# A change to a kernel

A Trainium2 kernel in raw Bass. Each change is traced through the code before it is run; then its result is given, and at the end why.

## The inputs

From the reference program:

~~~python
D_MODEL = 1024
BATCH = 1
SEQ = 2048
DEPTH = 1
MIX_WIDTH = D_MODEL
GROUP_WIDTH = MIX_WIDTH // 4
ATTN_HEADS = 4
ATTN_QK_DIM = GROUP_WIDTH // ATTN_HEADS // 2
ATTN_V_DIM = 2 * ATTN_QK_DIM
Q_BLOCK = 128
CONF_KERNEL = 31
SHORT_KERNEL = 3
POOL_WINDOWS = (2, 4, 8, 16)
POOL_GROUPS = len(POOL_WINDOWS)
POOL_GROUP_DIM = GROUP_WIDTH // POOL_GROUPS
D_FF = 4 * D_MODEL
EPS = 1e-6
N_MOD = 6
A_QK = ATTN_HEADS * 2 * ATTN_QK_DIM
A_V = ATTN_HEADS * ATTN_V_DIM
B_IN = 2 * GROUP_WIDTH
C_IN = 3 * GROUP_WIDTH
D_IN = GROUP_WIDTH
IN_WIDTH = 2 * A_QK + A_V + B_IN + C_IN + D_IN
IN_SPLITS = (A_QK, 2 * A_QK, 2 * A_QK + A_V, 2 * A_QK + A_V + B_IN, 2 * A_QK + A_V + B_IN + C_IN)
kernel_name = 'hybrid_parallel_headgroup_adaln_trunk'
_drawn_inputs = setup_inputs
def setup_inputs(seed: int = 0) -> dict:
    key = jax.random.key(seed)
    ks = jax.random.split(key, 24)
    f32 = jnp.float32
    nrm = lambda k, shape, sd: jax.random.normal(k, shape, f32) * sd
    L = DEPTH
    return {
        'x': nrm(ks[0], (BATCH, SEQ, D_MODEL), 1.0),
        'c': nrm(ks[1], (BATCH, D_MODEL), 1.0),
        'w_ada': nrm(ks[2], (L, D_MODEL, N_MOD * D_MODEL), D_MODEL ** -0.5),
        'b_ada': nrm(ks[3], (L, N_MOD * D_MODEL), 0.02),
        'norm1_g': 1.0 + nrm(ks[4], (L, D_MODEL), 0.02),
        'norm2_g': 1.0 + nrm(ks[5], (L, D_MODEL), 0.02),
        'w_in': nrm(ks[6], (L, D_MODEL, IN_WIDTH), D_MODEL ** -0.5),
        'w_out': nrm(ks[7], (L, MIX_WIDTH, D_MODEL), MIX_WIDTH ** -0.5),
        'q_norm_g': 1.0 + nrm(ks[8], (L, ATTN_QK_DIM), 0.02),
        'k_norm_g': 1.0 + nrm(ks[9], (L, ATTN_QK_DIM), 0.02),
        'lam_params': nrm(ks[10], (L, 4, ATTN_QK_DIM), 0.1),
        'attn_sub_g': 1.0 + nrm(ks[11], (L, ATTN_V_DIM), 0.02),
        'conf_dw_w': nrm(ks[12], (L, CONF_KERNEL, GROUP_WIDTH), CONF_KERNEL ** -0.5),
        'conf_dw_b': nrm(ks[13], (L, GROUP_WIDTH), 0.02),
        'conf_ln_g': 1.0 + nrm(ks[14], (L, GROUP_WIDTH), 0.02),
        'conf_ln_b': nrm(ks[15], (L, GROUP_WIDTH), 0.02),
        'short_conv_w': nrm(ks[16], (L, SHORT_KERNEL, GROUP_WIDTH), SHORT_KERNEL ** -0.5),
        'pool_w': nrm(ks[17], (L, POOL_GROUPS, POOL_GROUP_DIM, POOL_GROUP_DIM), POOL_GROUP_DIM ** -0.5),
        'pool_scale': 1.0 + nrm(ks[18], (L, GROUP_WIDTH), 0.1),
        'w_ff1': nrm(ks[19], (L, D_MODEL, D_FF), D_MODEL ** -0.5),
        'w_ff2': nrm(ks[20], (L, D_FF, D_MODEL), D_FF ** -0.5),
    }
def setup_inputs(seed=0):
    import zlib
    import numpy as np
    out = dict(_drawn_inputs(seed))
    spreads = {}
    factors = {'norm1_g': 3.268,
     'norm2_g': 14.17,
     'q_norm_g': 23.894,
     'k_norm_g': 22.683,
     'lam_params': 8.0,
     'attn_sub_g': 64.0,
     'conf_dw_b': 64.0,
     'conf_ln_g': 64.0,
     'conf_ln_b': 64.0,
     'pool_scale': 8.0}
    for name, (base, spread) in spreads.items():
        noise = np.random.default_rng([zlib.crc32(name.encode()), seed]).standard_normal(out[name].shape)
        drawn = base * np.exp(spread * noise) if base else spread * noise
        out[name] = __import__('jax').numpy.asarray(drawn.astype(out[name].dtype))
    for name, factor in factors.items():
        out[name] = (out[name] * factor).astype(out[name].dtype)
    return out
~~~

## The kernel

This version passes the check below. Parts that the changes do not touch are left out, as marked.

~~~python
from contextlib import ExitStack
import concourse.bass as bass
from concourse import mybir
F32 = mybir.dt.float32
F32R = mybir.dt.float32r
ALU = mybir.AluOpType
ACT = mybir.ActivationFunctionType
AX = mybir.AxisListType
P = 128
SEQ = 2048
D = 1024
DC = D // P
NT = SEQ // P
HALF = SEQ // 2
HT = HALF // P
BLK = 512
NB = HALF // BLK
GW = 256
GC = GW // P
D_FF = 4 * D
HEADS, QKD, VD = 4, 32, 64
MAPS = 2 * HEADS
SCALE = QKD ** -0.5
# ... lines 24 to 29 left out
Q0, K0, V0, VAL0, GATE0, BG0, CG0, XC0, UD0 = range(0, 9 * GW, GW)
# ... lines 31 to 33 left out
ITEM = DC * GW
KC_OUT = 4
FG = D_FF // GW
# ... lines 37 to 53 left out
UNITS = NT * HEADS
STEPS = UNITS + 7
def fills_of(u):
    out = [("stack", u // HEADS + 1, u % HEADS)] if u // HEADS + 1 < NT else []
    out += [("ln", 1, s) for s in (0, 1) if u == 2 + 2 * s]
    return out + [("att", j, f) for j in range(NT // 4) for f in range(GC) if u == 16 * j + 21 + f]
# ... lines 60 to 63 left out
def splits_at(u):
    return [(n, a) for n in range(1, NT) for a in range(2) if u == max(0, 4 * n - 6 + 2 * a)]
# ... lines 66 to 68 left out
def at_groups(u):
    n = u // HEADS + 1
    return [(k0, min(4, n - k0)) for k0 in range(0, n, 4)]
# ... lines 72 to 78 left out
def trunk(nc, x, c, w_ada, b_ada, norm1_g, norm2_g, w_in, w_out, q_norm_g, k_norm_g, lam_params,
# ... lines 80 to 82 left out
    with ctx:
        KB = 1024
        base = 16512
        def sb(name, kb, shape, dt=F32):
            return nc.alloc_sbuf_tensor_at("sb_" + name, shape, dt, offset=base + int(kb * KB))
        def sem(name):
            return ctx.enter_context(nc.semaphore(name))
        qkv_d = nc.dram_tensor("qkv_scratch", (SEQ, 3 * GW), F32).ap()
        mix_d = nc.dram_tensor("mix_scratch", (D, SEQ), F32).ap()
        ident = sb("ident", 0, [P, P])
# ... lines 93 to 98 left out
        gain_qk = sb("gain_qk", 3.75, [P, 2, QKD])
        gain_sub = sb("gain_sub", 4, [P, VD])
        lam_in = sb("lam_in", 4.25, [P, 4, QKD])
        small = sb("small", 4.75, [P, 96])
        silu_c = sb("silu_c", 5.125, [P, DC])
        gain1 = sb("gain1", 5.1875, [P, DC])
        shift1 = sb("shift1", 5.25, [P, DC])
        gain2 = sb("gain2", 5.3125, [P, DC])
        shift2 = sb("shift2", 5.375, [P, DC])
# ... lines 108 to 111 left out
        diag_sum = sb("diag_sum", 5.8125, [P, 2 * DC])
        eps_col, lam_neg = small[:, 0:1], small[:, 1:2]
        gate_row = sb("gate_row", 6, [P, 2, D])
        h_hi = sb("h_hi", 14, [P, DC, HALF], F32R)
        h_lo = sb("h_lo", 46, [P, DC, HALF], F32R)
# ... lines 117 to 121 left out
        h_tmp = sb("h_tmp", 150, [P, DC, P])
        conf = sb("conf", 154, [P, GC, TAPS - 1 + HALF])
        halo2 = sb("halo2", 162.25, [P, GC, 2])
        x_in = [sb(f"x_in{s}", 162.5 + 4 * s, [P, D]) for s in range(2)]
        prod = sb("prod", 170.5, [P, GC, 2 + HALF])
        pool_in = sb("pool_in", 170.5, [P, GC, HALF])
        ln_sq = [sb(f"ln_sq{h}", k, [P, GC, BLK]) for h, k in enumerate((170.5, 142))]
        ln_sig = [sb(f"ln_sig{h}", k, [P, BLK]) for h, k in enumerate((174.5, 146))]
        ln_rs = [sb(f"ln_rs{h}", k, [P, BLK]) for h, k in enumerate((176.5, 148))]
        stage = [sb(f"stage{s}", 179 + 2 * s, [P, BLK]) for s in range(2)]
        ud = sb("ud", 183, [P, GC, POOL_HALO + BLK])
        win_a = sb("win_a", 187.25, [P, POOL_HALO + BLK])
        win_b = sb("win_b", 189.5, [P, POOL_HALO + BLK])
        ada = sb("ada", 191.75, [P, 2 * D])
        qk_sq = sb("qk_sq", 199.75, [P, BLK])
        qkv_out = [sb(f"qkv_out{s}", 201.75 + 2 * s, [P, BLK]) for s in range(2)]
        ada_first = [sb(f"ada_first{s}", k, [P, 2 * D]) for s, k in enumerate((126, 134, 154, 171))]
        table1 = sb("table1", 183, [R_END1, P])
        table2 = sb("table2", 183.5, [R_END2, P])
        k_stack = sb("k_stack", 14, [P, MAPS, SEQ], F32R)
        scores = [sb(f"scores{s}", 94 + 16 * s, [P, 2, SEQ]) for s in range(3)]
        att = sb("att", 150, [P, NT, GW])
        v_sb = sb("v_sb", 166, [P, NT, GW])
        q_stack = [sb(f"q_stack{s}", 182 + 4 * s, [P, MAPS, P], F32R) for s in range(2)]
        q_split = sb("q_split", 190, [P, MAPS, 4, QKD], F32R)
        k_split = sb("k_split", 194, [P, MAPS, 4, QKD], F32R)
        qk_in = [sb(f"qk_in{s}", 198 + 2 * s, [P, 2, GW]) for s in range(2)]
        a_t = [sb(f"a_t{s}", 202 + 2 * s, [P, BLK]) for s in range(2)]
        att_sq = sb("att_sq", 78, [P, 4, GW])
        att_t = [sb(f"att_t{s}", 82 + 4 * s, [P, GC, BLK]) for s in range(2)]
        bst = sb("bst", 90, [P, 3, 24])
        inv_s = sb("inv_s", 90.5, [P, 4])
        ams = sb("ams", 91, [P, 48])
        x_new = sb("x_new", 150, [P, HT, D])
        u_hi = sb("u_hi", 182, [P, 2, HALF], F32R)
        u_lo = sb("u_lo", 190, [P, 2, HALF], F32R)
        mix_in = [sb(f"mix_in{s}", 182 + 4 * s, [P, DC, P]) for s in range(2)]
        mix_early = [sb(f"mix_early{s}", 198 + 4 * s, [P, DC, P]) for s in range(2)]
        w_raw_x = [sb(f"w_raw_x{s}", 166 + 8 * s, [P, ITEM]) for s in range(2)]
        wo_gated = sb("wo_gated", 194, [P, BLK])
        relu_t = [sb(f"relu_t{s}", 198 + 2 * s, [P, BLK]) for s in range(4)]
        xn2 = sb("xn2", 198, [P, D])
        h_tmp2 = sb("h_tmp2", 202, [P, DC, P])
        psum = ctx.enter_context(nc.psum_tensor("ps", [P, 8, BLK], F32))
        ps_t = psum[:, 0:2, :].rearrange("p a b -> p (a b)").rearrange("p (k t) -> p k t", t=P)
        tab_ld, bc_ld, dve_chain, act_chain, pool_chain = [sem(n) for n in (
            "tab_ld", "bc_ld", "dve_chain", "act_chain", "pool_chain")]
        const_ready, tab_t, tab_col, sigc_ready, siluc_ready = [sem(n) for n in (
            "const_ready", "tab_t", "tab_col", "sigc_ready", "siluc_ready")]
        ada0_ld = [sem(f"ada0_ld{s}") for s in range(4)]
        ada0_used, mod1_mm, mod1_ready = sem("ada0_used"), sem("mod1_mm"), sem("mod1_ready")
        ada_ld, ada_used = sem("ada_ld"), sem("ada_used")
# ... lines 174 to 181 left out
        proj_ready = sem("proj_ready")
        qsq_ready, qss_ready, qrms_ready, qn_ready = [sem(n) for n in (
            "qsq_ready", "qss_ready", "qrms_ready", "qn_ready")]
        qkv_ready, qkv_st = sem("qkv_ready"), [sem(f"qkv_st{s}") for s in range(2)]
# ... lines 186 to 192 left out
        qk_ld, v_ld = [sem("qk_ld0"), sem("qk_ld1")], sem("v_ld")
        split_hi, split_lo, x_fill, x_read = [sem(n) for n in ("split_hi", "split_lo", "x_fill", "x_read")]
# ... lines 195 to 208 left out
        OUTS = projections()
        OUT_NO = {o: n for n, o in enumerate(OUTS)}
# ... lines 211 to 214 left out
        def prob(u, m, c0, n):
            s = u % 3
            if u // HEADS < NT // 2:
                return scores[s][:, 0, m * HALF + c0:m * HALF + c0 + n]
            return scores[s][:, m, c0:c0 + n]
        def ln_bank(h, b, s):
            return psum[:, 7, :] if (h, b) == (1, 1) else bank(OUT_NO["ln", h, b, s])
        def ln_summed(h, b, s):
            return (x_fill, FILL_NO["ln", 1, s] + 1) if (h, b) == (1, 1) else (proj_ready, OUT_NO["ln", h, b, s] + 1)
# ... lines 224 to 227 left out
        def released(o):
            kind, h, a, b = OUTS[o]
            if kind == "qk":
                return qn_ready, h * HT + a + 1
            if kind == "v":
                return v_ready, h * HT // 2 + a // 2 + 1
            if kind == "ln":
                return ln_read(h, a, b)
            n = chan_no(h, a, b)
            if kind in ("gate", "cg"):
                return gated_ready, n + h * NB * GC + (NB * GC if kind == "cg" else 0) + 1
            return {"ud": ud_ready, "pool": poolout_ready, "val": conf_ready, "xc": prod_ready,
                    "bg": short_ready}[kind], n + 1
# ... lines 241 to 247 left out
        qkv_v = qkv_d.rearrange("(t p) d -> p t d", p=P)
        mix_v = mix_d.rearrange("(k p) t -> p k t", p=P)
        def used(w):
# ... lines 251 to 255 left out
            return proj_ready, OUT_NO[last] + 1
# ... lines 257 to 270 left out
        def heads_tails(a):
            if a == 0:
                return q_split[:, :, 0:2, :], q_split[:, :, 2:4, :]
            return k_split[:, :, 0:4:2, :], k_split[:, :, 1:4:2, :]
# ... lines 275 to 286 left out
        def by_k8(a):
            return a.rearrange("p (k n) -> p k n", k=DC)
# ... lines 289 to 294 left out
        def _(sp):
# ... lines 296 to 315 left out
            def load_w_in(w):
# ... lines 317 to 319 left out
                sp.dma_start(by_k8(w_raw[:, :]), w_in_v[:, :, c0:c0 + GW]).then_inc(w_ld, 16)
            for k in range(DC):
# ... lines 322 to 334 left out
            def load_ada(h, k):
                if h * DC + k:
                    sp.wait_ge(ada_used, h * DC + k)
                gate0, norm0 = (2 + 3 * h) * D, (3 + h) * D
                sp.dma_start(ada[:, 0:D], w_ada_v[:, k, gate0:gate0 + D]).then_inc(ada_ld, 16)
                sp.dma_start(ada[:, D:2 * D], w_ada_v[:, k, norm0:norm0 + D]).then_inc(ada_ld, 16)
            def store_qk(n):
                sp.wait_ge(qk_ready, n + 1)
                s = slot_of_qk(n)
                sp.dma_start(qkv_v[:, n, 0:2 * GW], qkv_out[s][:, :]).then_inc(qkv_st[s], 16)
            def store_v(h, t):
                s = slot_of_v(h, t)
                sp.wait_ge(v_ready, h * HT // 2 + t // 2 + 1)
                sp.dma_start(qkv_v[:, h * HT + t:h * HT + t + 2, 2 * GW:3 * GW],
                             qkv_out[s][:, :].rearrange("p (t d) -> p t d", t=2)).then_inc(qkv_st[s], 16)
            def store_mixer(h, chunk, ready):
                for b in range(NB):
                    for cc in range(GC):
                        n = chan_no(h, cc, b)
                        t0 = h * HALF + b * BLK
                        sp.wait_ge(ready, n + 1)
                        sp.dma_start(mix_v[:, chunk + cc, t0:t0 + BLK], stage[n % 2][:, :]).then_inc(stage_st[n % 2], 16)
            def store_ln(h, b):
# ... lines 358 to 363 stand in the diff
                    store_v(n // HT, n % HT - 1)
            load_w_in(1)
            for h in range(2):
                w0 = h * NI
                for t in range(HT):
                    n = h * HT + t
                    if t == 0:
                        load_w_in(w0 + 2)
                    if n + 2 < NT:
                        load_x(n + 2)
                    if t >= 2:
                        store_turn(n - 2)
                    if t == 2:
                        load_w_in(w0 + 3)
                    if t == 3:
                        load_ada(h, 0)
                store_turn(h * HT + HT - 2)
                load_w_in(w0 + 4)
                store_turn(h * HT + HT - 1)
                load_ada(h, 1)
                load_w_in(w0 + 5)
                load_w_in(w0 + 6)
                load_ada(h, 2)
                load_ada(h, 3)
                if h:
                    store_ln(0, 0)
                load_w_in(w0 + 7)
                load_ada(h, 4)
                if h:
                    store_ln(0, 1)
                load_w_in(w0 + 8)
                load_ada(h, 5)
                if h == 0:
                    load_w_in(NI)
                load_ada(h, 6)
                store_mixer(h, 6, poolout_ready)
# ... lines 400 to 409 stand in the diff
            sp.wait_ge(h_ready, NT)
            def load_w_out(hc, i):
                w = 2 * NI + hc * C_ITEMS + i
                raw = wo_raw(hc, i)
                if raw is w_raw:
                    raw_free(w if hc or i == 0 else w - 2)
                sp.dma_start(by_k2(raw[:, :]), w_out_v[:, 2 * i:2 * i + 2, :]).then_inc(wo_loaded(hc, i)[0], 16)
            def load_mix(n):
# ... lines 418 to 434 stand in the diff
            def store_att(j):
                sp.wait_ge(x_read, FILL_NO["att", j, 1] + 1)
                sp.dma_start(mix_v[:, 0:2, j * BLK:(j + 1) * BLK], att_t[j % 2][:, :, :]).then_inc(attt_st[j % 2], 16)
            for j in range(NT // 4 - 1):
                store_att(j)
            for s in range(2):
                sp.wait_ge(attt_st[s], 16)
                sp.wait_ge(ln_st[s], 32)
            sp.wait_ge(sc_mm, SC_NO[UNITS])
            for n in (0, 1):
                load_mix(n)
            sp.wait_ge(pv_mm, AT_NO[UNITS])
            load_w_out(0, 1)
            load_w_out(0, 2)
            store_att(NT // 4 - 1)
            load_w_out(0, 3)
            for hc in range(2):
                w0 = 2 * NI + hc * C_ITEMS
                if hc:
                    for s in range(2):
# ... lines 455 to 475 left out
                def load_ff(g):
                    w = 2 * g + (w0 + KC_OUT)
                    raw_free(w)
                    sp.dma_start(by_k8(w_raw[:, :]), w_ff1_v[:, :, bass.ds(g * GW, GW)]).then_inc(w_ld, 16)
# ... lines 480 to 488 left out
            sp.wait_ge(out_st, 16 * NT)
        @block.gpsimd
        def _(pool):
# ... lines 492 to 497 left out
            link(pool.memset(ident[:, :], 0.0))
            pool.affine_select(out=ident[:, :], in_=ident[:, :], compare_op=ALU.not_equal, fill=1.0,
# ... lines 500 to 503 left out
            pool.memset(ones_mean[:, :], 1.0 / GW)
            pool.memset(eps_col, EPS).then_inc(const_ready, 1)
            def norm_gain(n):
                pool.wait_ge(qn_ready, n + 1)
                v = qkv_out[slot_of_qk(n)][:, :].rearrange("p (a m d) -> p a m d", a=2, d=QKD)
                if n == 0:
                    pool.wait_ge(bc_ld, 16 * BROADCASTS)
                pool.tensor_tensor(out=v[:, 0], in0=v[:, 0], op=ALU.mult,
                                   in1=gain_qk[:, 0:1, :].to_broadcast([P, MAPS, QKD]))
                pool.tensor_tensor(out=v[:, 1], in0=v[:, 1], op=ALU.mult,
                                   in1=gain_qk[:, 1:2, :].to_broadcast([P, MAPS, QKD])).then_inc(qk_ready, 1)
# ... lines 515 to 542 left out
            def split_tail(n, a):
                pool.wait_ge(split_hi, 2 * n + a + 1)
                hi, lo = heads_tails(a)
                src = qk_in[n % 2][:, a, :].rearrange("p (m o d) -> p m o d", o=1, d=QKD).to_broadcast([P, MAPS, 2, QKD])
                pool.tensor_tensor(out=lo, in0=src, in1=f32(hi), op=ALU.subtract).then_inc(split_lo, 1)
# ... lines 548 to 560 left out
        def _(act):
# ... lines 562 to 573 left out
            def modulate(n, tmp, gain, shift):
# ... lines 575 to 577 left out
                for k in range(DC):
# ... lines 579 to 585 left out
            A(ident_r[:, :], ident[:, :], ACT.Copy)
# ... lines 587 to 602 left out
            def qk_square(n):
                o = OUT_NO["qk", n // HT, n % HT, 0]
                act.wait_ge(proj_ready, o + 1)
# ... lines 606 to 611 left out
                A(small[:, 48:64], small[:, 32:48], ACT.Sqrt, bias=eps_col, scale=1.0 / QKD).then_inc(qrms_ready, 1)
# ... lines 613 to 629 left out
            def each_block(kind, h, evacuate, middle=lambda: None):
                for b in range(NB):
                    if b:
                        middle()
                    for cc in range(GC):
                        o = OUT_NO[kind, h, cc, b]
                        act.wait_ge(proj_ready, o + 1)
# ... lines 637 to 649 left out
            def copy_v(h, t):
                o, s = OUT_NO["v", h, t, 0], slot_of_v(h, t)
                act.wait_ge(proj_ready, o + 1)
                if stores_before_v(h, t):
                    act.wait_ge(qkv_st[s], 16 * stores_before_v(h, t))
                A(qkv_out[s][:, :], bank(o), ACT.Copy).then_inc(v_ready, 1)
            for h in range(2):
                w0 = h * NI
                for t in range(HT):
# ... lines 659 to 662 left out
                    if n + 2 < NT:
# ... lines 664 to 679 left out
                each_block("gate", h, to_gated(ACT.Sigmoid), (lambda: ln_root(0, 0)) if h else (lambda: None))
                w_in_head(w0 + 6)
                if h:
                    ln_silu(0, 0)
                    ln_square(0, 1)
                    ln_root(0, 1)
                    ln_silu(0, 1)
                w_in_head(w0 + 7)
                each_block("ud", h, to_ud)
                w_in_head(w0 + 8)
                act.wait_ge(conf_ready, NB * GC * (h + 1))
                each_block("cg", h, to_gated(ACT.Copy))
                each_block("pool", h, to_pool_stage)
                if h == 0:
                    w_in_head(NI)
                    w_in_head(NI + 1)
                    modulate(HT, h_tmp, gain1, shift1)
                    act.wait_ge(*used(NI - 1))
                    h_head(HT, h_tmp)
                else:
# ... lines 700 to 706 stand in the diff
                    act.wait_ge(qk_ld[n % 2], 16 * (n // 2 + 1))
                if n:
                    act.wait_ge(x_fill, FILL_NO["stack", n - 1, 2 * a + 1] + 1)
                src = qk_in[n % 2][:, a, :].rearrange("p (m o d) -> p m o d", o=1, d=QKD).to_broadcast([P, MAPS, 2, QKD])
                A(hi, src, ACT.Copy).then_inc(split_hi, 1)
            def read_fill(x):
                kind, i, f = FILLS[x]
                if kind == "ln":
                    if f:
                        ln_root(1, 1)
                    return
                act.wait_ge(x_fill, x + 1)
                if kind == "stack":
                    m0, src = 4 * (f % 2), psum[:, 7, :].rearrange("p (m t) -> p m t", m=4)
                    dst = q_stack[i % 2][:, m0:m0 + 4, :] if f < 2 else k_stack[:, m0:m0 + 4, i * P:(i + 1) * P]
                else:
                    if i >= 2 and f == 0:
                        act.wait_ge(attt_st[i % 2], 16)
                    src, dst = psum[:, 7, :], att_t[i % 2][:, f, :]
                A(dst, src, ACT.Copy).then_inc(x_read, 1)
            def exps(u):
                i, s = u // HEADS, u % 3
                n = (i + 1) * P
                act.wait_ge(max_ready, u + 1)
                for m in range(2):
                    A(prob(u, m, 0, n), prob(u, m, 0, n), ACT.Exp, scale=SCALE, bias=bst[:, s, 10 + m:11 + m],
                      accum_out=bst[:, s, 12 + m:13 + m]).then_inc(exp_done, 1)
            def read_at(u, part):
                if not 0 <= u < UNITS:
                    return
                for g, (k0, nk) in list(enumerate(at_groups(u)))[part]:
                    gn = AT_NO[u] + g
                    act.wait_ge(at_mm, gn + 1)
                    if gn >= 2:
                        act.wait_ge(pv_mm, gn - 1)
                    A(a_t[gn % 2][:, 0:nk * P], psum[:, 4 + gn % 2, 0:nk * P], ACT.Copy).then_inc(at_ready, 1)
            def wo_head(hc, i, before):
                w_head(2 * NI + hc * C_ITEMS + i, wo_slot(hc, i), wo_loaded(hc, i), before, wo_raw(hc, i))
            def mix_head(n):
                act.wait_ge(mix_ld[n % 2], 16 * (n // 2 + 1))
                t = n % HT
# ... lines 748 to 753 stand in the diff
                for n, a in splits_at(u):
                    split_head(n, a)
                if u == 3:
                    ln_square(1, 1)
                if u == 6:
                    ln_silu(1, 1)
                for x in fills_at(u):
                    read_fill(x)
                read_at(u - 2, slice(0, 2))
                if 0 <= u - 1 < UNITS:
                    exps(u - 1)
                read_at(u - 2, slice(2, 4))
                j = (u - 19) // 16
                if j >= 0 and u == 16 * j + 19:
                    act.wait_ge(ams_ready, j + 1)
                    A(ams[:, 16:32], ams[:, 0:16], ACT.Sqrt, bias=eps_col, scale=1.0 / VD).then_inc(arms_ready, 1)
                if u == UNITS + 1:
                    act.wait_ge(sc_mm, SC_NO[UNITS])
                    mix_head(0)
# ... lines 773 to 775 left out
            for hc in range(2):
# ... lines 777 to 790 left out
                for t in range(HT):
                    n = NT + n0 + t
# ... lines 793 to 809 left out
                rms_root(NT + n0 + HT - 1)
                modulate(NT + n0 + HT - 1, h_tmp2, gain2, shift2)
                h_head(NT + n0 + HT - 1, h_tmp2)
                ff2_head(0, 0, True)
                act.wait_ge(h_ready, NT + n0 + HT)
# ... lines 815 to 849 left out
        def _(dve):
# ... lines 851 to 880 left out
            def w_in_tail(w):
                w_tail(w, w % 3)
# ... lines 883 to 886 left out
            def columns(rows, n, tmp):
                blocks = tmp.rearrange("p (m c) -> p m c", c=P)
                link(V.tensor_tensor(out=blocks, in0=rows.rearrange("p a n -> p (a n)").rearrange("p (m c) -> p m c", c=P),
                                     in1=ident[:, :].rearrange("p (o c) -> p o c", o=1).to_broadcast([P, n, P]), op=ALU.mult))
                link(V.tensor_reduce(out=diag_sum[:, 0:n], in_=blocks, axis=AX.X, op=ALU.add))
            groups = [(cc, slice(64 * s, 64 * s + 64), 2 << (2 * cc + s)) for cc in range(GC) for s in range(2)]
            for cc, part, win in groups:
                V.memset(inv_win[part, cc:cc + 1], 1.0 / win)
                ins = V.memset(inv_first[part, cc, :], 1.0 / win)
            link(ins)
            for cc, part, win in groups:
                for t in range(win - 1):
                    V.memset(inv_first[part, cc, t:t + 1], 1.0 / (t + 1))
            dve.wait_ge(sigc_ready, 1)
            V.tensor_tensor(out=silu_c[:, :], in0=silu_c[:, :], in1=col1[:, R_C:R_B], op=ALU.mult).then_inc(siluc_ready, 1)
            dve.wait_ge(bc_ld, 16 * BROADCASTS)
            pairs = small[:, 32:96].rearrange("p (a d) -> p a d", d=QKD)
            link(V.tensor_tensor(out=pairs, in0=lam_in[:, 0:4:2, :], in1=lam_in[:, 1:4:2, :], op=ALU.mult))
            V.tensor_reduce(out=small[:, 4:6], in_=pairs, axis=AX.X, op=ALU.add).then_inc(lam_sums, 1)
            dve.wait_ge(lam_exp, 1)
            V.scalar_tensor_tensor(out=lam_neg, in0=small[:, 7:8], scalar=-LAM_INIT, in1=small[:, 6:7],
                                   op0=ALU.add, op1=ALU.subtract)
            V.tensor_scalar(gain_sub[:, :], gain_sub[:, :], 1.0 - LAM_INIT, None, ALU.mult)
            for n in range(2):
                dve.wait_ge(x_ld[n], 16)
# ... lines 912 to 918 stand in the diff
            link(V.tensor_tensor(out=gain1[:, :], in0=diag_sum[:, DC:2 * DC], in1=col1[:, R_B + 8:R_B + 16], op=ALU.add))
            V.scalar_tensor_tensor(out=gain1[:, :], in0=gain1[:, :], scalar=1.0, in1=col1[:, R_N1:R_N2],
                                   op0=ALU.add, op1=ALU.mult).then_inc(mod1_ready, 1)
            V.memset(conf[:, :, 0:TAPS - 1], 0.0)
# ... lines 923 to 928 stand in the diff
                                axis=AX.X, op=ALU.add).then_inc(qss_ready, 1)
            def qk_normalise(n):
                s = slot_of_qk(n)
                dve.wait_ge(qrms_ready, n + 1)
                link(V.reciprocal(small[:, 64:80], small[:, 48:64]))
                if stores_before_qk(n):
                    dve.wait_ge(qkv_st[s], 16 * stores_before_qk(n))
                r = small[:, 64:80].rearrange("p (a o) -> p a o", o=1).to_broadcast([P, 2 * MAPS, QKD])
                V.tensor_tensor(out=qkv_out[s][:, :].rearrange("p (a d) -> p a d", d=QKD),
                                in0=bank(OUT_NO["qk", n // HT, n % HT, 0]).rearrange("p (a d) -> p a d", d=QKD),
                                in1=r, op=ALU.mult).then_inc(qn_ready, 1)
            def conv_taps(h):
                for b in range(NB):
                    marks = []
                    dve.wait_ge(conf_ready, NB * GC * h + GC * (b + 1))
                    for j in range(TAPS):
                        for cc in range(GC):
                            w = col2[:, R_DWW + GC * j + cc:R_DWW + GC * j + cc + 1]
                            src, dst = conf[:, cc, b * BLK + j:b * BLK + j + BLK], acc[:, cc, b * BLK:(b + 1) * BLK]
                            if j == 0:
# ... lines 949 to 961 left out
            def pump(taps, n):
                for _ in range(n):
                    next(taps, None)
# ... lines 965 to 993 left out
            def in_prod(h, cc, b):
                o = OUT_NO["xc", h, cc, b]
                dve.wait_ge(proj_ready, o + 1)
# ... lines 997 to 999 left out
            def short(h, cc, b):
# ... lines 1001 to 1011 left out
                dve.wait_ge(proj_ready, o + 1)
                V.tensor_tensor(out=y, in0=y, in1=bank(o), op=ALU.mult).then_inc(short_ready, 1)
            def read_modulation(h):
                dve.wait_ge(ada_used, DC * (h + 1))
                V.tensor_tensor(out=gate_row[:, h, :], in0=gate_row[:, h, :],
                                in1=psum[:, 5:7, :].rearrange("p a n -> p (a n)"), op=ALU.add)
                columns(psum[:, 0:2, :], DC, h_tmp[:, :, :].rearrange("p k t -> p (k t)"))
                r = R_B + (3 + h) * DC
                if h == 0:
                    V.tensor_tensor(out=shift2[:, :], in0=diag_sum[:, 0:DC], in1=col1[:, r:r + DC], op=ALU.add).then_inc(mod2_ready, 1)
                else:
                    link(V.tensor_tensor(out=gain2[:, :], in0=diag_sum[:, 0:DC], in1=col1[:, r:r + DC], op=ALU.add))
                    V.scalar_tensor_tensor(out=gain2[:, :], in0=gain2[:, :], scalar=1.0, in1=col1[:, R_N2:R_DWB],
                                           op0=ALU.add, op1=ALU.mult).then_inc(mod2_ready, 1)
            taps = iter(())
            blocks = [(cc, b) for b in range(NB) for cc in range(GC)]
            for h in range(2):
                w0 = h * NI
                for t in range(HT):
                    n = h * HT + t
                    if n + 2 < NT:
# ... lines 1033 to 1036 left out
                    if n + 2 < NT:
# ... lines 1038 to 1041 left out
                    if t == 0:
                        w_in_tail(w0 + 2)
                    pump(taps, 3)
                w_in_tail(w0 + 3)
                qk_sums(h * HT + HT - 1)
                qk_normalise(h * HT + HT - 1)
                w_in_tail(w0 + 4)
                pump(taps, 9 * TAPS)
                if h:
                    ln_sub(0, 0)
                w_in_tail(w0 + 5)
                if h:
                    ln_scale(0, 0)
                w_in_tail(w0 + 6)
                if h:
                    ln_sub(0, 1)
                for cc, b in blocks:
                    blk = slice(b * BLK, (b + 1) * BLK)
                    o = OUT_NO["val", h, cc, b]
                    dve.wait_ge(proj_ready, o + 1)
# ... lines 1062 to 1064 left out
                    if (cc, b) == (GC - 1, 0):
                        taps = conv_taps(h)
                    if b or cc == GC - 1:
                        pump(taps, 6)
                    if h and (cc, b) == (GC - 1, 0):
                        ln_scale(0, 1)
                w_in_tail(w0 + 7)
                pump(taps, 16)
                for cc, b in blocks:
                    if (cc, b) == (0, 1):
                        w_in_tail(w0 + 8)
                    pooled(h, cc, b)
                    pump(taps, 7)
                dve.wait_ge(proj_ready, OUT_NO["pool", h, GC - 1, NB - 1] + 1)
                link(V.tensor_copy(prod[:, :, 0:STAPS - 1], halo2[:, :, :]))
                for cc, b in blocks:
                    in_prod(h, cc, b)
                    if h == 0 and cc == b == 0:
                        w_in_tail(NI)
                    pump(taps, 7)
                dve.wait_ge(prod_ready, NB * GC * (h + 1))
                read_modulation(h)
                if h:
                    ln_sub(1, 0)
                for cc, b in blocks:
                    short(h, cc, b)
# ... lines 1091 to 1097 stand in the diff
                    h_tail(HT, h_tmp)
                    link(V.tensor_copy(halo2[:, :, :], prod[:, :, HALF:HALF + STAPS - 1]))
            pump(taps, 9 * TAPS)
            dve.wait_ge(proj_ready, len(OUTS))
            def read_scores(u):
                i, s = u // HEADS, u % 3
                nch = len(sc_chunks(i))
                if u >= 3:
                    dve.wait_ge(at_mm, AT_NO[u - 2])
                for m in range(2):
                    for ch, (c0, n) in enumerate(sc_chunks(i)):
                        r = SC_NO[u] + m * nch + ch
                        dve.wait_ge(sc_mm, r + 1)
                        V.tensor_scalar(prob(u, m, c0, n), psum[:, r % 4, 0:n], 1.0, None, ALU.mult, ALU.max,
                                        accum_out=bst[:, s, 4 * m + ch:4 * m + ch + 1]).then_inc(sc_read, 1)
                dve.wait_ge(sc_read, SC_NO[u + 1])
                link(V.tensor_reduce(out=bst[:, s, 8:10], axis=AX.X, op=ALU.max,
                                     in_=bst[:, s, 0:8].rearrange("p (m c) -> p m c", m=2)[:, :, 0:nch]))
                V.tensor_scalar(bst[:, s, 10:12], bst[:, s, 8:10], -SCALE, None, ALU.mult).then_inc(max_ready, 1)
            def combine(u):
# ... lines 1118 to 1123 left out
                V.scalar_tensor_tensor(out=prob(u, 0, 0, n), in0=prob(u, 1, 0, n), scalar=bst[:, s, 16:17],
                                       in1=prob(u, 0, 0, n), op0=ALU.mult, op1=ALU.add).then_inc(a_ready, 1)
# ... lines 1126 to 1138 left out
            for u in range(STEPS):
# ... lines 1140 to 1143 left out
                if u == NT // 2 * HEADS:
# ... lines 1145 to 1171 left out
            for hc in range(2):
# ... lines 1173 to 1177 left out
                for t in range(HT):
# ... lines 1179 to 1182 left out
                    for cb in range(2):
# ... lines 1184 to 1190 left out
                        if t and cb == 0:
                            h_tail(NT + n - 1, h_tmp2)
                    if t == HT - 1:
                        w_tail(w0 + KC_OUT, 0)
                    mean_square(NT + n, x_new[:, t, :])
                    if t:
                        dve.wait_ge(xt_ready, NT + n)
                    normalise(NT + n, x_new[:, t, :], xn2[:, :])
# ... lines 1199 to 1205 left out
                h_tail(NT + n0 + HT - 1, h_tmp2)
# ... lines 1207 to 1256 left out
        def _(pe):
# ... lines 1258 to 1265 left out
            def transposes(n, src):
# ... lines 1267 to 1269 left out
                for k in range(DC):
                    ins = nc.tensor.transpose(ps_t[:, k, :], src[:, k * P:(k + 1) * P], ident[:, :])
# ... lines 1272 to 1274 left out
            nc.tensor.transpose(psum[:, 0, 0:R_END1], table1[:, :], ident[0:R_END1, 0:R_END1])
            nc.tensor.transpose(psum[:, 1, 0:R_END2], table2[:, :], ident[0:R_END2, 0:R_END2]).then_inc(tab_t, 1)
            pe.wait_ge(siluc_ready, 1)
            for k in range(DC):
                pe.wait_ge(ada0_ld[k % 4], 16 * (k // 4 + 1))
                for m in range(4):
                    ins = M(psum[:, 2 + m, :], silu_c[:, k:k + 1].to_broadcast([P, P]), ada_first[k % 4][:, m * BLK:(m + 1) * BLK],
                            start=(k == 0), stop=(k == DC - 1), skip_group_check=True)
                ins.then_inc(ada0_used if k < DC - 1 else mod1_mm, 1)
            pe.wait_ge(tab_col, 2)
            transposes(0, x_in[0])
            def free(o):
                if o >= 4:
                    pe.wait_ge(*released(o - 4))
# ... lines 1289 to 1292 left out
            def project_rows(h, t, w, dst):
                tok = slice(t * P, (t + 1) * P)
                wh, wl = w8(w, w_hi), w8(w, w_lo)
                return mm3(dst, [(h_hi[:, k, tok], h_lo[:, k, tok], wh[:, k, :], wl[:, k, :]) for k in range(DC)])
            def project_cols(kind, h, w, middle=lambda: None):
# ... lines 1298 to 1300 left out
                for b in range(NB):
# ... lines 1302 to 1304 left out
                    for cc in range(GC):
# ... lines 1306 to 1308 left out
                        ins = mm3(bank(o), [(wh[:, k, col], wl[:, k, col], h_hi[:, k, tok], h_lo[:, k, tok])
                                            for k in range(DC)])
                        ins.then_inc(proj_ready, 1)
            def modulation(h, k):
                pe.wait_ge(ada_ld, 32 * (h * DC + k + 1))
                if h and k == 0:
                    pe.wait_ge(mod2_ready, 1)
                for n, to in enumerate((5, 6, 0, 1)):
                    ins = M(psum[:, to, :], silu_c[:, k:k + 1].to_broadcast([P, P]), ada[:, n * BLK:(n + 1) * BLK],
                            start=(k == 0), stop=(k == DC - 1), skip_group_check=True)
                ins.then_inc(ada_used, 1)
# ... lines 1320 to 1328 left out
            def layer_norm(kind, h, s):
                if h and kind in LN_AT:
                    free(OUT_NO[("ln",) + LN_AT[kind] + (s,)])
                    ln_sum(*LN_AT[kind], s).then_inc(proj_ready, 1)
            def project_v(h, t):
# ... lines 1334 to 1336 left out
                return project_rows(h, t, h * NI + 2, bank(o)[:, t % 2 * GW:(t % 2 + 1) * GW])
# ... lines 1338 to 1340 left out
            for h in range(2):
                w0 = h * NI
                for t in range(HT):
# ... lines 1344 to 1350 left out
                    project_rows(h, t, w0, bank(o)[:, 0:GW])
                    item_ready(w0 + 1)
                    project_rows(h, t, w0 + 1, bank(o)[:, GW:2 * GW]).then_inc(proj_ready, 1)
# ... lines 1354 to 1356 left out
                    if t:
                        ins = project_v(h, t)
                        if t % 2:
                            ins.then_inc(proj_ready, 1)
                modulation(h, 0)
                project_cols("gate", h, w0 + 3, lambda: modulation(h, 1))
                modulation(h, 2)
                project_cols("val", h, w0 + 4)
                modulation(h, 3)
                project_cols("ud", h, w0 + 5)
                modulation(h, 4)
                project_cols("cg", h, w0 + 6)
                modulation(h, 5)
                for b in range(NB):
                    for cc in range(GC):
                        o = OUT_NO["pool", h, cc, b]
                        free(o)
                        pe.wait_ge(pool_y, chan_no(h, cc, b) + 1)
                        if h == 0 and b == 0 and cc == 0:
                            pe.wait_ge(bc_ld, 16 * BROADCASTS)
                        M(bank(o), pool_blk[:, cc, :], pool_in[:, cc, b * BLK:(b + 1) * BLK],
                          start=True, stop=True).then_inc(proj_ready, 1)
# ... lines 1379 to 1386 stand in the diff
                kind, i, f = FILLS[x]
                if x:
                    pe.wait_ge(x_read, x)
                if kind == "ln":
                    ln_sum(1, 1, f).then_inc(x_fill, 1)
                    return
                if kind == "stack":
                    a = f // 2
                    pe.wait_ge(split_lo, 2 * i + a + 1)
                    src = f32((k_split if a else q_split)[:, :, :, :]).rearrange("p m s d -> p m (s d)")
                    srcs = [src[:, 4 * (f % 2) + m, :] for m in range(4)]
                else:
                    pe.wait_ge(att_ready, i + 1)
                    srcs = [att[:, 4 * i + t, f * P:(f + 1) * P] for t in range(4)]
                for m, s in enumerate(srcs):
                    ins = nc.tensor.transpose(psum[:, 7, m * P:(m + 1) * P], s, ident[:, :])
                ins.then_inc(x_fill, 1)
            def score(u, between):
                i, hd = u // HEADS, u % HEADS
                if hd == 0:
                    pe.wait_ge(x_read, FILL_NO["stack", i, 3] + 1)
                r = SC_NO[u]
                for m in range(2):
                    for c0, n in sc_chunks(i):
# ... lines 1411 to 1414 left out
                        diag = c0 + n == (i + 1) * P
                        ins = M(psum[:, r % 4, 0:n], q_stack[i % 2][:, 2 * hd + m, :], k_stack[:, 2 * hd + m, c0:c0 + n],
                                start=True, stop=not diag, skip_group_check=diag)
                        if diag:
                            ins = M(psum[:, r % 4, n - P:n], ident_r[:, :], mask_r[:, :], start=False, stop=True,
                                    skip_group_check=True)
                        ins.then_inc(sc_mm, 1)
                        r += 1
            def attend(u):
                if not 0 <= u < UNITS:
                    return
                i, hd = u // HEADS, u % HEADS
                s = u % 3
                pe.wait_ge(a_ready, u + 1)
                groups = at_groups(u)
                if u == 0:
                    pe.wait_ge(v_ld, 16)
                def turn(g):
                    gn, (k0, nk) = AT_NO[u] + g, groups[g]
                    if gn >= 2:
# ... lines 1435 to 1441 stand in the diff
                    pe.wait_ge(at_ready, gn + 1)
                    if g == 0 and u:
                        pe.wait_ge(o_read, u)
                    for k in range(nk):
                        ins = M(psum[:, 6, 0:VD], a_t[gn % 2][:, k * P:(k + 1) * P],
                                v_sb[:, k0 + k, hd * VD:(hd + 1) * VD], start=(k0 + k == 0), stop=(k0 + k == i))
                    ins.then_inc(pv_mm, 1)
                last = len(groups) - 1
                turn(0)
                if last:
                    turn(1)
                yield
                for g in range(last + 1):
                    product(g)
                    if g + 2 <= last:
                        turn(g + 2)
# ... lines 1458 to 1463 stand in the diff
                pieces = attend(u - 2)
                if u < UNITS:
                    score(u, pieces)
                for _ in pieces:
                    pass
            pe.wait_ge(x_read, len(FILLS))
            pe.wait_ge(o_read, UNITS)
            pe.wait_ge(sc_read, SC_NO[UNITS])
            pe.wait_ge(at_ready, AT_NO[UNITS])
            for hc in range(2):
                w0 = 2 * NI + hc * C_ITEMS
                n0 = hc * HT
                for t in range(HT):
                    n, tok = n0 + t, slice(t * P, (t + 1) * P)
                    pe.wait_ge(mix_ready, n + 1)
                    for cb in range(2):
                        if cb and t:
                            transposes(NT + n - 1, xn2)
                        o, col = 2 * n + cb, slice(cb * BLK, (cb + 1) * BLK)
                        if t >= 2:
# ... lines 1484 to 1486 left out
                        for i in range(KC_OUT):
# ... lines 1488 to 1490 left out
                            for kk in range(2):
# ... lines 1492 to 1495 left out
                                ins = M(psum[:, 4 + o % 4, :], h_lo[:, k, tok], wh, start=False, stop=(k == DC - 1))
                        ins.then_inc(wo_mm, 1)
                def group(g, q, first=False):
# ... lines 1499 to 1501 left out
                    for b in range(NB):
                        for j in range(2):
                            f = 2 * b + j
                            if first and f == 1:
                                transposes(NT + n0 + HT - 1, xn2)
                            if not (first and b == 0):
                                pe.wait_ge(relu_ready, 4 * g + (4 * FG * hc + f - 1))
                            if first:
                                pe.wait_ge(h_ready, NT + n0 + 4 * (b + 1))
                            col, tok = slice(j * P, (j + 1) * P), slice(b * BLK, (b + 1) * BLK)
                            wh, wl = by_k8(w_hi[s1][:, :]), by_k8(w_lo[s1][:, :])
                            ins = mm3(psum[:, 2 + f % 2, :], [(wh[:, k, col], wl[:, k, col], h_hi[:, k, tok], h_lo[:, k, tok])
                                                              for k in range(DC)])
# ... lines 1515 to 1551 left out
~~~

## The check

Each version is built for the chip and then run in the instruction-level simulator with its race detector on. The run must end, and the outputs must be finite and agree with the reference within bounds. A version can fail by a data race, a semaphore race, a deadlock, NaN or inf, wrong values, a read of memory that it has not written, or a refusal by the build. The simulator fills memory that was never written with NaN and refuses most reads of bytes that still belong to an earlier tile.

## Change 1, to the kernel above

~~~diff
--- before.py
+++ after.py
@@ -358,6 +358,11 @@
                 blk = slice(b * BLK, (b + 1) * BLK)
                 sp.wait_ge(lnout_ready, GC * (NB * h + b + 1))
                 sp.dma_start(mix_v[:, 2:4, h * HALF + b * BLK:h * HALF + (b + 1) * BLK], acc[:, :, blk]).then_inc(ln_st[b], 16)
+            def load_qk(i):
+                if i >= 2:
+                    sp.wait_ge(split_lo, 2 * (i - 1))
+                sp.dma_start(qk_in[i % 2][:, :, :],
+                             qkv_v[:, i, 0:2 * GW].rearrange("p (a d) -> p a d", a=2)).then_inc(qk_ld[i % 2], 16)
             def store_turn(n):
                 store_qk(n)
                 if n % 2:
@@ -400,10 +405,14 @@
                 load_ada(h, 7)
                 if h == 0:
                     load_w_in(NI + 1)
+                else:
+                    for s in range(2):
+                        sp.wait_ge(qkv_st[s], 16 * (NT + NT // 2) // 2)
+                    load_qk(0)
+                    load_qk(1)
                 store_mixer(h, 4, short_ready)
             store_ln(1, 0)
             for s in range(2):
-                sp.wait_ge(qkv_st[s], 16 * (NT + NT // 2) // 2)
                 sp.wait_ge(stage_st[s], 16 * 4 * NB * GC // 2)
             sp.wait_ge(proj_ready, len(OUTS))
             sp.wait_ge(mod2_ready, 2)
@@ -418,17 +427,13 @@
                 if n % HT >= 2:
                     sp.wait_ge(mix_ready, n - 1)
                 sp.dma_start(mix_buf(n)[:, :, :], mix_v[:, :, n * P:(n + 1) * P]).then_inc(mix_ld[n % 2], 16)
-            for i in range(NT):
-                if i >= 2:
-                    sp.wait_ge(split_lo, 2 * (i - 1))
-                sp.dma_start(qk_in[i % 2][:, :, :],
-                             qkv_v[:, i, 0:2 * GW].rearrange("p (a d) -> p a d", a=2)).then_inc(qk_ld[i % 2], 16)
+            sp.dma_start(v_sb[:, :, :], qkv_v[:, :, 2 * GW:3 * GW]).then_inc(v_ld, 16)
+            for i in range(2, NT):
+                load_qk(i)
                 if i == 4:
                     store_ln(1, 1)
                 if i == 6:
                     load_w_out(0, 0)
-                if i == 1:
-                    sp.dma_start(v_sb[:, :, :], qkv_v[:, :, 2 * GW:3 * GW]).then_inc(v_ld, 16)
             def store_out(hc, t):
                 sp.wait_ge(ff2_read, (hc + 1) * FG * 2 * HT - 2 * (HT - 1 - t))
                 sp.dma_start(out_v[:, hc * HT + t, :], x_new[:, t, :]).then_inc(out_st, 16)
@@ -700,7 +705,6 @@
                     ln_square(1, 0)
                     ln_root(1, 0)
                     ln_silu(1, 0)
-            act.wait_ge(proj_ready, len(OUTS))
             def split_head(n, a):
                 hi, lo = heads_tails(a)
                 if a == 0:
@@ -748,6 +752,7 @@
                 A(h_hi[:, :, t * P:(t + 1) * P], mix_buf(n)[:, :, :], ACT.Copy).then_inc(mixhi_ready, 1)
             split_head(0, 0)
             split_head(0, 1)
+            act.wait_ge(proj_ready, len(OUTS))
             for x in range(4):
                 read_fill(x)
             for u in range(STEPS):
@@ -912,7 +917,6 @@
                 mean_square(n, x_in[n])
                 normalise(n, x_in[n][:, :], x_in[n][:, :])
             w_in_tail(0)
-            w_in_tail(1)
             dve.wait_ge(mod1_mm, 1)
             columns(psum[:, 2:6, :], 2 * DC, ada_first[0][:, :])
             V.tensor_tensor(out=shift1[:, :], in0=diag_sum[:, 0:DC], in1=col1[:, R_B:R_B + 8], op=ALU.add)
@@ -923,6 +927,7 @@
             V.memset(ud[:, :, 0:POOL_HALO], 0.0)
             link(V.memset(halo2[:, :, :], 0.0))
             h_tail(0, h_tmp)
+            w_in_tail(1)
             def qk_sums(n):
                 dve.wait_ge(qsq_ready, n + 1)
                 V.tensor_reduce(out=small[:, 32:48], in_=qk_sq[:, :].rearrange("p (a d) -> p a d", d=QKD),
@@ -1091,7 +1096,7 @@
                     if h == 0 and cc == b == 0:
                         w_in_tail(NI + 1)
                     if h or (cc, b) != blocks[-1]:
-                        pump(taps, 5 if h else 3)
+                        pump(taps, 3)
                     if h and (cc, b) == (GC - 1, 0):
                         ln_scale(1, 0)
                 if h == 0:
@@ -1379,8 +1384,7 @@
                 project_cols("xc", h, w0 + 7, lambda: modulation(h, 6))
                 modulation(h, 7)
                 project_cols("bg", h, w0 + 8, (lambda: None) if h else next_tile)
-            for o in range(len(OUTS) - 4, len(OUTS)):
-                pe.wait_ge(*released(o))
+            pe.wait_ge(*released(max(o for o in range(len(OUTS)) if o % 4 == 3)))
             pe.wait_ge(mod2_ready, 2)
             pe.wait_ge(hmod_ready, NT)
             def fill(x):
@@ -1435,7 +1439,7 @@
                         pe.wait_ge(at_ready, gn - 1)
                     for k in range(nk):
                         ins = nc.tensor.transpose(psum[:, 4 + gn % 2, k * P:(k + 1) * P],
-                                                  scores[s][:, 0, (k0 + k) * P:(k0 + k + 1) * P], ident[:, :])
+                                                  prob(u, 0, (k0 + k) * P, P), ident[:, :])
                     ins.then_inc(at_mm, 1)
                 def product(g):
                     gn, (k0, nk) = AT_NO[u] + g, groups[g]
@@ -1458,6 +1462,8 @@
                     yield
             for x in range(4):
                 fill(x)
+            for o in range(len(OUTS) - 4, len(OUTS)):
+                pe.wait_ge(*released(o))
             for u in range(STEPS):
                 for x in fills_at(u):
                     fill(x)
~~~

### Trace

1. The diff, in order.
- SP: `load_qk(i)` becomes a function. It writes `qk_in[i % 2]` and increments `qk_ld`.
- SP, h=1: after `load_ada(h, 7)`, the `qkv_st` waits and `load_qk(0)`, `load_qk(1)` are issued. The later `qkv_st` waits go.
- SP: the `v_sb` load comes first, then a loop over i=2..15.
- ACT: `wait_ge(proj_ready, len(OUTS))` moves below `split_head(0, 0)` and `split_head(0, 1)`.
- DVE: `w_in_tail(1)` moves after `h_tail(0, h_tmp)`.
- DVE: the pump count 5 becomes 3 for h=1.
- PE: before the first fills, only the last output with o % 4 == 3 must be released. The four-output wait moves after them.
- PE: the transpose source becomes `prob(u, 0, ...)`.

2. Addresses of the early load. `qk_in[s]` is `[P, 2, GW]` in F32: 512 elements, 2 KiB, at 198 + 2s. So `qk_in[0]` holds 198 to 200 and `qk_in[1]` holds 200 to 202. Their former occupants are:
- `ada`, at 191.75 with 2048 elements (8 KiB), ending at 199.75.
- `qk_sq`, 199.75 to 201.75.
- `qkv_out[0]`, 201.75 to 203.75.

Each of these needs an order before the new load.

3. `qk_sq` and `qkv_out[0]`. There are 16 qk stores and 8 v stores, 24 in all, 12 per slot. The wait value is 16 * 24 // 2 = 192 = 12 * 16, so both slots' stores have landed. The last qk store waits `qk_ready` 16, which follows `qn_ready`, `qrms_ready` and `qss_ready`, the last being DVE's read of `qk_sq`. Both tenants are finished. The same waits order the DRAM read of `qkv_scratch` after its writes.

4. `ada`. Does anything order its last use before `load_qk(0)`? On SP with h=1, `load_ada(1, 7)` waits `ada_used` 15, then issues two DMAs. The second writes `ada[:, D:2*D]`, bytes 195.75 to 199.75. Next come the `qkv_st` waits, already satisfiable from the row-projection phase, then `load_qk(0)`, which writes 198 to 200. The shared bytes are 198 to 199.75, ada columns (198 - 191.75) * 256 = 1600 through 2047. No `ada_ld` or `ada_used` 16 wait lies between.

5. The reader on PE. `modulation(1, 7)` waits `ada_ld` 32 * 16 = 512 and reads `ada[:, n * BLK:(n + 1) * BLK]` for n=3, columns 1536 to 2047, into bank 1. Only afterwards does it increment `ada_used` to 16. It comes after `project_cols("xc", 1, ...)`. `load_qk(0)` for i=0 skips its `split_lo` wait, so PE has no edge to it.

6. Could an earlier SP wait supply the edge? `store_mixer(h, 6, poolout_ready)` stands before `load_ada(1, 7)`, and pool outputs precede xc on PE. `ada_used` 15 covers k=6 only. `store_mixer(h, 4, short_ready)` comes after the new loads. In the version before, `proj_ready` at `len(OUTS)` and `mod2_ready` 2 stood between `load_ada(1, 7)` and the qk loads. DVE's `read_modulation(1)` waits `ada_used` 16 before `mod2_ready` 2. That cover is gone for i=0. The two DMAs do not order each other either: the Trainium skill's DMA page says DMAs through the same engine are not ordered and only the full completion semaphore orders them. So there is a write against write, and a write against PE's read, both unordered.

7. The effect if the qk load lands first or last: columns 1600 to 2047 could hold q/k values in the modulation product, or `qk_in[0]` could receive ada bytes. Either ordering is open on every run. This is a data race, independent of left-out lines.

8. ACT's early split. `k_split` holds 194 to 198 and `q_split` 190 to 194; both share bytes with `ada` from 191.75. `split_head(0, a)` now waits only `qk_ld`, plus whatever ACT's program order gives through the ln work for (1, 0). The place of ("ln", 1, 0, s) in PE's order is left out, so this overlap is not decided here.

9. `stage`. Formerly SP waited `stage_st` before issuing `load_qk(0)`, so ACT's `qk_ld` wait also covered the stage stores. `stage[1]` holds 181 to 183 and `q_stack[0]` 182 to 186. ACT's `read_fill(0)` writes `q_stack[0]` after `proj_ready` `len(OUTS)` and `x_fill`. Neither waits for the final `short` store DMA that reads `stage[1]`. `released` for bg gives at most `short_ready`, which marks DVE's write, not the DMA's read. This looks like a second lost order, with the other guards in left-out lines.

10. `v_sb`, 166 to 182, is still loaded after the `stage_st`, `proj_ready` and `mod2_ready` waits, and after the `qkv_st` waits earlier on the same queue. Loads for i=2..15 keep `split_lo` 2 * (i - 1). For i=2, `split_lo` 2 means both halves of tile 0 are consumed from slot 0. The counts 16 * (n // 2 + 1) on `qk_ld` still match.

11. PE's fill release. Fills write bank 7, which is output bank o % 4 == 3. The wait on the highest such o frees it. Banks 4 to 6 are first used in `attend`, after the moved four waits; modulation's banks 0, 1, 5 and 6 are held by `mod2_ready` 2. That narrowing closes.

12. DVE. `w_in_tail(1)` still precedes the row loop, and PE's `item_ready(w0 + 1)` needs it after tile 0's first projection, so no cycle shows. The pump change leaves more taps, and `pump(taps, 9 * TAPS)` follows. The bodies of ACT's head order are left out.

13. The `prob` source. For u // HEADS < 8 it gives `scores[s][:, 0, c0:c0 + n]`. For later tiles it gives `scores[s][:, 0, ...]` with m=0. Both equal the old bytes, with width P.

14. Ranking. The `ada` overlap of step 4 is met first, in the tail of h=1, and no schedule orders it. The `q_stack`/`stage` overlap comes later. Neither makes a wait unsatisfiable, and wrong values would be only a consequence. The race detector should stop at `load_qk(0)` against `load_ada(1, 7)` or PE's read of `ada`.

Verdict before the run: it fails with a data race (chance of passing: 4 in 100).

### Result

The version failed with a data race.

~~~text
RaceCondition: Single-core race (core 0)
WRITE(sb_qk_in0_122) without proper synchronization with prior op WRITE(sb_ada_102) that updates ada_ld to 512, but this WRITE only waited on ada_ld >= 480. Both are SDMA packets (numbered per (queue, engine) ring, over the whole run, in the order their producers registered them): prior is packets on HWDGE queue of SP (qSPDynamicHW) engines 0,1,2,3,4,5,6,7,8,9,10,11,12,13,14,15 (#131 on engine 0); current is packets on HWDGE queue of SP (qSPDynamicHW) engines 0,1,2,3,4,5,6,7,8,9,10,11,12,13,14,15 (#132 on engine 0): same ring (engine 0), but no packet from #131 up to (not including) #132 carri [cut]
Prior Instruction I-388 :  SP DMACopy out=[dt.float32@sb_ada_102_set+1024:[[2048, 128], [1, 1024]]] in=[dt.float32@in_w_ada_set+5509120:[[6144, 128], [1, 1024]]] queue=qSPDynamicHW mode=Copy oob_is_err=True cce_op=AluOpType.bypass single_packet=False ant_dge_precooked=True  update:S[ada_ld]+=16
Current Instruction I-391 :  SP DMACopy wait:S[qkv_st1]>=192 out=[dt.float32@sb_qk_in0_122_set:[[512, 128], [1, 512]]] in=[dt.float32@qkv_scratch_set:[[768, 128], [1, 512]]] queue=qSPDynamicHW mode=Copy oob_is_err=True cce_op=AluOpType.bypass single_packet=False ant_dge_precooked=True  update:S[qk_ld0]+=16
~~~

## Trying a fix

Steps 4 to 6 found it: `sb_ada_102`, `ada_ld` 512, is the second DMA of `load_ada(1, 7)`, and `sb_qk_in0_122` is `load_qk(0)`. It needs `ada_used` 16. Step 9's lost order, `stage[1]` under `q_stack[0]`, needs `stage_st[1]` 128 on ACT.

~~~diff
--- before.py
+++ after.py
@@ -409,4 +409,5 @@
                     for s in range(2):
                         sp.wait_ge(qkv_st[s], 16 * (NT + NT // 2) // 2)
+                    sp.wait_ge(ada_used, 2 * DC)
                     load_qk(0)
                     load_qk(1)
@@ -754,4 +755,5 @@
             split_head(0, 1)
             act.wait_ge(proj_ready, len(OUTS))
+            act.wait_ge(stage_st[1], 16 * 4 * NB * GC // 2)
             for x in range(4):
                 read_fill(x)
~~~

`ada_used` 16 follows PE's wait for `ada_ld` 512 and its last read, so `qk_in`, `q_split` and `k_split` are ordered behind `ada`. Eight stores per `stage` slot give 128 before `read_fill(0)` writes `q_stack[0]`. Neither wait forms a visible cycle: `modulation(1, 7)` needs no short store, and the short stores need no fill. The remaining risk is another order that the early loads dropped, resting on the left-out buffers and helper bodies. Chance of passing: 83 in 100.

The patched version passed the check.

The pass bears out that the `ada_used` wait closes the reported race; the ACT wait guards other bytes, `stage[1]` under `q_stack[0]`. The patched version was not run on a chip. The patch cures the fault: SP waits until PE has read the last `ada` data. It gives up the overlap of `load_qk(0)` with `modulation(1, 7)`, but keeps the load ahead of `store_mixer(1, 4, short_ready)`. No run tested the `stage_st[1]` wait alone, so its need is not proven. No other printed place needs mending.

## Why change 1 failed

The deciding rule is from the Trainium skill's DMA page: sharing a queue or engine does not order a later DMA's write after an earlier DMA's write. An order that starts from the earlier DMA's full completion count does, and here it must also follow PE's last read. Before the change, SP waited `mod2_ready` 2 ahead of the qk loads, and DVE's `read_modulation(1)` waits `ada_used` 16 before it raises that semaphore.

A chip is exposed as well, with corrupted modulation weights or q/k values possible (not run).

The trace in hindsight. The verdict before the run was right. Steps 4 to 6 decided it: the shared bytes, a count one short before the load, and the lost `mod2_ready` cover. Step 11 rested on the left-out definition of `bank`, and steps 8 and 12 on left-out bodies and order. Step 8's doubt about the splits over `ada` is closed in the patched version, because `ada_used` 16 precedes `load_qk(0)` and ACT waits `qk_ld`. Step 9's order, `q_stack[0]` from 182 over `stage[1]` up to 183, was not reached by the failing run. The patched version supplies it with ACT's `stage_st[1]` wait of 128, which leaves the addresses as they were.

To carry over. When a load is hoisted above a group of waits, list every earlier tenant of its destination bytes and of the buffers its consumers then write, and find for each a remaining order that covers the last write and the last read. An `ada_used` count one short, 15 for 16, leaves exactly the last load open.
